# A change to a kernel

A Trainium2 kernel in raw Bass. Each change is traced through the code before it is run; then its result is given, and at the end why.

## The inputs

From the reference program:

~~~python
D_MODEL = 1024
BATCH = 1
SEQ = 1024
DEPTH = 1
MIX_WIDTH = D_MODEL
PLE_DIM = 256
DA_WIDTH = MIX_WIDTH // 2
DA_HEADS = 4
DA_V_DIM = DA_WIDTH // DA_HEADS
DA_HEAD_DIM = DA_V_DIM // 2
ROT_DIM = DA_HEAD_DIM // 4
ROPE_THETA = 500000.0
Q_BLOCK = 128
HG_WIDTH = MIX_WIDTH - DA_WIDTH
HG_HEADS = 4
HG_KEY_DIM = HG_WIDTH // HG_HEADS
HG_VAL_DIM = HG_WIDTH // HG_HEADS
CHUNK = 64
D_FF = 2816
CONV_WIDTH = 3
EPS = 1e-6
IN_SPLIT_SIZES = (
    DA_HEADS * 2 * DA_HEAD_DIM,
    DA_HEADS * 2 * DA_HEAD_DIM,
    DA_HEADS * DA_V_DIM,
    HG_HEADS * HG_KEY_DIM,
    HG_HEADS * HG_KEY_DIM,
    HG_HEADS * HG_KEY_DIM,
    HG_HEADS * HG_VAL_DIM,
    HG_HEADS * HG_VAL_DIM,
)
IN_COLS = sum(IN_SPLIT_SIZES)
IN_SPLIT_POINTS = tuple(int(c) for c in np.cumsum(IN_SPLIT_SIZES)[:-1])
HEAD_DIM = 64
CONV_HEADS = 4
ATTN_HEADS = 8
SGU_HEADS = 4
CONV_W = CONV_HEADS * HEAD_DIM
ATTN_W = ATTN_HEADS * HEAD_DIM
SGU_W = SGU_HEADS * HEAD_DIM
D_MIX = CONV_W + ATTN_W + SGU_W
def setup_inputs(seed=0):
    out = dict(first_inputs(seed))
    for name, value in second_inputs(seed + 1).items():
        if name != "x":
            out[name + "_2"] = value
    return out
def setup_inputs(seed=0):
    import zlib
    import numpy as np
    out = dict(_drawn_inputs(seed))
    spreads = {}
    factors = {'lam_q1': 64.0,
     'hg_lb_gamma': 3.104,
     'ffn_conv_b': 5.149,
     'norm_ple_g': 6.537,
     'q_norm_g_2': 5.144,
     'k_norm_g_2': 7.132,
     'sgu_norm_g_2': 6.376,
     'sgu_b_2': 4.696,
     'norm3_g_2': 36.358}
    for name, (base, spread) in spreads.items():
        noise = np.random.default_rng([zlib.crc32(name.encode()), seed]).standard_normal(out[name].shape)
        drawn = base * np.exp(spread * noise) if base else spread * noise
        out[name] = jnp.asarray(drawn.astype(out[name].dtype))
    for name, factor in factors.items():
        out[name] = (out[name] * factor).astype(out[name].dtype)
    return out
~~~

## The kernel

This version passes the check below. Parts that the changes do not touch are left out, as marked.

~~~python
import itertools
from contextlib import ExitStack
import numpy as np
import concourse.bass as bass
from concourse import mybir
F32 = mybir.dt.float32
F32R = mybir.dt.float32r
I32 = mybir.dt.int32
ALU = mybir.AluOpType
ACT = mybir.ActivationFunctionType
AX_X = mybir.AxisListType.X
P = 128
T = 1024
HALF = 512
KT = 8
# ... lines 16 to 20 left out
LEVELS = 7
# ... lines 22 to 24 left out
TWO_PI = 2.0 * np.pi
# ... lines 26 to 34 left out
NVEC = _at
DER = {}
# ... lines 37 to 39 left out
    DER[_name] = _at
    _at += _n
NDER = _at
U_DA = 0
U_HG = U_DA + 3 * HEADS
U_OUT = U_HG + 5 * HEADS
# ... lines 46 to 75 left out
B_OF = ("T4", "T1", "T3", "B11", "T2", "B21", "B22")
# ... lines 77 to 112 left out
        self.before = [max([m for m in range(n) if self.slot[m] == self.slot[n]], default=None)
                       for n in range(self.entries)]
# ... lines 115 to 185 left out
MAGIC = 1.5 * 2.0**23
_c2 = np.floor((TWO_PI - 6.28125) * 2.0**20) / 2.0**20
TURN = (6.28125, float(_c2), float(np.float32(TWO_PI - 6.28125 - _c2)))
def half_no(u, hf):
    return 2 * u + hf + 1
# ... lines 191 to 193 left out
def filling(u0, n, slots, nk=KT, first=0, end=None):
    steps = [(u, hf, k) for u in range(u0, u0 + n) for hf in range(2) for k in range(nk)][first:end]
# ... lines 196 to 200 left out
def da_slots(h):
    if h + 1 < HEADS:
        return filling(*da_fill(h), 3 * KT + 3)
    steps = filling(*da_fill(h), 1)[0]
    return [[steps.pop(0) for _ in range(n)] for n in (1, 1, 0) + (1, 2, 1) * (KT - 1) + (1, 1, 0)]
def da_calm(u):
    h, n = divmod(u - U_DA - 6, 3)
    if h + 1 < HEADS:
        return KT * h + (3, 6, 8)[n], KT * h + (4, 7, 9)[n]
    return ((KT * h + 5, KT * h + 6), (KT * h + 8, KT * h + 8))[n]
def hg_fill(h):
    return (U_HG + 5 * (h + 1), 3)
def hg_slots(h):
    steps = filling(*hg_fill(h), 1)[0]
# ... lines 215 to 217 left out
def out_fill():
    steps = filling(U_OUT, KT, 1, HEADS, 0, 51)[0]
# ... lines 220 to 227 left out
def sb_slots(p):
# ... lines 229 to 231 left out
    steps = filling(*sb_fill(p), 1)[0]
# ... lines 233 to 235 left out
def bass_two_blocks(nc, io):
    ctx = ExitStack()
    with ctx:
        def at(name, cols, off, dt=F32, parts=P):
            shape = [parts, *cols] if isinstance(cols, tuple) else [parts, cols]
            return nc.alloc_sbuf_tensor_at(name, shape, dt, offset=SBUF_BASE + off)
        def sem(name):
            return ctx.enter_context(nc.semaphore(name))
        KB = 1024
        a_hi = at("a_hi", (KT, T), 0, F32R)
        a_lo = at("a_lo", (KT, T), 32 * KB, F32R)
# ... lines 247 to 250 left out
        w_raw = at("w_raw", (2, T), 160 * KB)
        w_hi = at("w_hi", (2, T), 168 * KB, F32R)
        w_lo = at("w_lo", (2, T), 176 * KB, F32R)
        rstd = at("rstd", T, 184 * KB)
        TMP = 188 * KB
        pad_a = at("pad_a", (2, 1032), TMP)
        sq = at("sq", (2, 1032), TMP)
        c_buf = at("c_buf", T, TMP + 8256)
        ss = at("ss", T, TMP + 8256 + 4096)
        CST = TMP + 8256 + 8192
        ident = at("ident", P, CST)
        cst = at("cst", 104, CST + 512)
        vec = at("vec", NVEC, CST + 928)
        VEC_END = CST + 928 + (4 * NVEC + 31) // 32 * 32
        der = at("der", NDER, VEC_END)
        SM_END = VEC_END + (4 * NDER + 31) // 32 * 32
        rows = at("rows", (2, 16), SM_END)
# ... lines 268 to 270 left out
        one = cst[:, 0:1]
        invf = cst[:, 4:5]
        lower_rows, upper_rows = cst[:, 72:104], cst[:, 56:88]
        heads = (cst[:, 24:56], cst[:, 8:40])
        S0 = 64 * KB
# ... lines 276 to 282 left out
        dq = [at("dq_even", (2, T), S0), at("dq_odd", (2, T), 144 * KB)]
        dqs = [[at(f"dqs{m}_even", T, (152 + 4 * m) * KB, F32R) for m in range(2)],
               [at(f"dqs{m}_odd", T, TMP + 8256 + 4096 * m, F32R) for m in range(2)]]
        dkk = [[at(f"dkk{m}_even", T, S0 + (53 + 4 * m) * KB, F32R) for m in range(2)],
               [at(f"dkk{m}_odd", T, TMP + 4096 * m, F32R) for m in range(2)]]
        dkl = [at("dkl_even", T, S0 + 4 * KB, F32R), at("dkl_odd", T, 148 * KB, F32R)]
        dqz = [at("dqz0", T, S0 + 28 * KB, F32R), at("dqz1", T, S0 + 36 * KB, F32R)]
        dv = at("dv", T, S0 + 8 * KB)
        dvt = at("dvt", (KT, P), S0 + 12 * KB)
        de0 = at("de0", (2, T), S0 + 16 * KB)
        de1 = at("de1", T, S0 + 24 * KB)
# ... lines 294 to 302 stand in the diff
        hq = [at("hq_even", T, S0), at("hq_odd", T, TMP)]
        hz = [[at("hzf_even", T, S0 + 4 * KB), at("hzb_even", T, S0 + 8 * KB)],
              [at("hzf_odd", T, TMP + 4 * KB), at("hzb_odd", T, TMP + 8256 + 4096)]]
# ... lines 306 to 315 left out
        hmask = at("hmask", (LEVELS, P), TMP + 8256, I32)
# ... lines 317 to 336 left out
        past = at("past", T, TMP)
        ctri = at("ctri", P, TMP + 4 * KB)
# ... lines 339 to 408 left out
        ps = ctx.enter_context(nc.psum_tensor("ps", [P, 8, HALF], F32))
        def banks(a, n=2):
            return ps[:, a:a + n, :].rearrange("p a b -> p (a b)")
# ... lines 412 to 414 left out
        hidden = [nc.dram_tensor(f"hidden{ff.turn}", (ff.n_mids, P, 7, HALF), F32, kind="Internal").ap()
# ... lines 416 to 418 left out
        vec_in = sem("vec_in")
        param_in = sem("param_in")
        w_in = [sem(f"w_in{s}") for s in range(2)]
        w_hi_done = sem("w_hi_done")
        w_split = sem("w_split")
        acc_full = sem("acc_full")
        acc_free = sem("acc_free")
# ... lines 426 to 428 left out
        h_hi = sem("h_hi")
        h_lo = sem("h_lo")
        sq_ready = sem("sq_ready")
        ss_ready = sem("ss_ready")
# ... lines 433 to 443 left out
        rstd_ready = sem("rstd_ready")
        dve_step = sem("dve_step")
        act_step = sem("act_step")
# ... lines 447 to 456 stand in the diff
        z_in = sem("z_in")
        swap_dma = sem("swap_dma")
        der_ready = sem("der_ready")
        lam_mm = sem("lam_mm")
        lam_exp = sem("lam_exp")
        swapped = sem("swapped")
        qk_ready = sem("qk_ready")
# ... lines 464 to 549 left out
        qk_high = sem("qk_high")
        a_free = sem("a_free")
        qk_low = sem("qk_low")
        e_mm = sem("e_mm")
        e_out = sem("e_out")
# ... lines 555 to 561 stand in the diff
                    sp_.dma_start(w_raw[:, k, :], io["w_mix"][k]).then_inc(w_in[k], 16)
                elif k == 2:
# ... lines 564 to 584 stand in the diff
                if i:
                    sp_.wait_ge(qk_ready, 2 * h + 1)
                elif h > 1:
                    sp_.wait_ge(st_sum, N_DA + h - 1)
                else:
                    sp_.wait_ge(qk_ready, 2)
                for r in (0, 64):
                    sp_.dma_start(ang[r:r + 8, :], dq[h % 2][r + 8:r + 16, t, :]).then_inc(swap_dma, 16)
                    sp_.dma_start(ang[r + 8:r + 16, :], dq[h % 2][r:r + 8, t, :]).then_inc(swap_dma, 16)
            def pad_queries(h):
                sp_.wait_ge(qk_high, 4 * h + 4)
                sp_.wait_ge(scored, 2 * KT * h)
                for m in range(2):
                    r = slice(64 * m, 64 * m + 64)
                    sp_.dma_start(dqz[m][r, :].bitcast(F32), dqs[h % 2][m][r, :].bitcast(F32)).then_inc(z_in, 16)
            def spread_factors(n):
# ... lines 601 to 603 left out
                sp_.wait_ge(fac_out, 16 * (i + 1))
                sp_.wait_ge(mix_ready, i)
                if i >= HEADS:
# ... lines 607 to 613 stand in the diff
                load_mix(U_DA + 3 * h + 4)
                if h > 1:
                    spread_factors(N_DA + h - 2)
                swap_rows(h, 1)
                load_mix(U_DA + 3 * h + 5)
                pad_queries(h)
                load_mix(U_DA + 3 * h + 6)
            spread_factors(N_DA + HEADS - 2)
            def weights(name, u0, n, cols=(T, T), first=0, skip=0):
                src = io[name]
                def load(i, s, u):
                    sp_.wait_ge(w_split, u - 1)
                    sp_.dma_start(w_raw[:, s, 0:cols[s]],
                                  src[bass.ds(2 * i + s + skip, 1), :, 0:cols[s]].rearrange("u p n -> (u p) n")
                                  ).then_inc(w_in[s], 16)
# ... lines 629 to 692 left out
            def store_hidden(ff, m):
                sp_.wait_ge(hid_comb, ff.mid0 + m + 1)
                dst = hidden[ff.turn][m]
# ... lines 696 to 770 left out
            def spread_qk_factors(p):
# ... lines 772 to 775 left out
                for t in range(2):
                    for hh in range(2):
                        src = qk_factors[p - 1, :, 2 * t + hh, :].rearrange("(o r) c -> o r c", o=1)
                        sp_.dma_start(spread_qk[64 * hh:64 * hh + 64, t, :].rearrange("p (r c) -> p r c", r=4),
                                      src.to_broadcast([64, 4, T // 4])).then_inc(qk_fac_in, 16)
            for u in range(U_SB, U_OUT2):
# ... lines 782 to 784 left out
                sp_.wait_ge(w_split, u - 1)
                sp_.dma_start(w_raw[:, u % 2, :], io["w_mix2"][u - U_SB]).then_inc(w_in[u % 2], 16)
# ... lines 787 to 791 left out
        def _(pool):
            pool.memset(der[:, DER["zero"]:DER["zero"] + 1], 0.0).then_inc(der_ready, 1)
            pool.wait_ge(der_ready, 1)
# ... lines 795 to 800 stand in the diff
                def one_unit(u, s, turn, high_there, calm=None):
                    if not high_there:
                        if calm:
                            pool.wait_ge(w_ready, calm[0])
                        pool.wait_ge(w_in[s], 16 * (turn + 1))
                        pool.wait_ge(acc_full, half_no(u - 2, 1))
                        nc.gpsimd.tensor_tensor(w_hi[:, s, 0:cols[s]], w_raw[:, s, 0:cols[s]],
                                                zero.to_broadcast([P, cols[s]]), ALU.add).then_inc(w_hi_done, 1)
                    pool.wait_ge(w_hi_done, u + 1)
                    if calm:
                        pool.wait_ge(w_ready, calm[1])
# ... lines 812 to 824 stand in the diff
                            one_unit(u0 + 2 * i + s, s, u0 // 2 + i, False)
            def split_ahead(u):
                s = u % 2
                pool.wait_ge(w_in[s], 16 * (u // 2 + 1))
                pool.wait_ge(acc_full, half_no(u - 2, 1))
                nc.gpsimd.tensor_tensor(w_hi[:, s, :], w_raw[:, s, :], zero.to_broadcast([P, T]),
                                        ALU.add).then_inc(w_hi_done, 1)
                pool.wait_ge(w_hi_done, u + 1)
                nc.gpsimd.tensor_tensor(w_lo[:, s, :], w_raw[:, s, :], w_hi[:, s, :].bitcast(F32),
                                        ALU.subtract).then_inc(w_split, 1)
            def sums_of_squares(q, k):
                pool.wait_ge(sq_ready, q + k + 1)
                if k:
                    pool.wait_ge(ss_ready, q + k)
                else:
                    pool.wait_ge(ss_zero, 1)
                nc.gpsimd.tensor_tensor(ss[:, :], ss[:, :], sq[:, k % 2, 0:T], ALU.add).then_inc(ss_ready, 1 if k < 5 else 3)
# ... lines 842 to 856 left out
            def feed_forward(ff, of, u0):
# ... lines 858 to 936 left out
                                combine(m, sums_of)
                for h in range(2):
# ... lines 939 to 945 stand in the diff
            feed_forward(FF1, of1, U_PLE)
            split(U_PLE + 2, U_SB - U_PLE)
# ... lines 948 to 950 left out
            split(U_SB + 4, U_OUT2 - U_SB - 4)
            lows_and_sums(FF2, U_OUT2, T, Q_2)
            feed_forward(FF2, of2, U_PLE2)
            split(U_PLE2 + 2, KT - 2)
        @block.tensor
        def _(pe):
            mm = nc.tensor.matmul
            def k_step(u, hf, k, s, hi, lo, nk, bank=None, free=None, at_=None):
                bank = hf if bank is None else bank
                n = k if at_ is None else at_
                if n == 0 and hf == 0:
                    pe.wait_ge(w_split, u + 1)
                if n == 0 and free is not None:
                    pe.wait_ge(acc_free, free)
                elif n == 0 and bank == hf and not (isinstance(u, int) and half_no(u, hf) <= 2):
                    pe.wait_ge(acc_free, half_no(u, hf) - 2)
                cols = slice(hf * HALF, hf * HALF + HALF)
                wh, wl = w_hi[:, s, k * P:(k + 1) * P], w_lo[:, s, k * P:(k + 1) * P]
                mm(ps[:, bank, :], wh, hi[:, k, cols], start=(n == 0), stop=False)
                mm(ps[:, bank, :], wh, lo[:, k, cols], start=False, stop=False)
                last = mm(ps[:, bank, :], wl, hi[:, k, cols], start=False, stop=(n == nk - 1))
                if n == nk - 1:
                    last.then_inc(acc_full, 1)
                return last
            def gemm_half(u, hf, s, hi, lo, nk, wait_k=None, first=0, end=None):
                for k in range(first, nk if end is None else end):
                    if wait_k:
                        wait_k(k)
                    k_step(u, hf, k, s, hi, lo, nk)
# ... lines 980 to 982 left out
            def fill_out(slot):
                for u, hf, k in slot:
# ... lines 985 to 994 left out
                    cols = slice(hf * HALF, hf * HALF + HALF)
# ... lines 996 to 1001 left out
            def gated_half(u, hf, k):
# ... lines 1003 to 1007 left out
                cols = slice(hf * HALF, hf * HALF + HALF)
# ... lines 1009 to 1038 left out
            def row_sums(*sources, first=0, more=False):
                for n, src in enumerate(sources):
                    ends = n + 1 == len(sources)
                    for half, ones in enumerate((lower_rows, upper_rows)):
                        for r in range(4):
                            c = 2 * r + half
                            last = mm(ps[32 * r:32 * r + 32, 7, first:first + P], ones, src[:, c * P:(c + 1) * P],
                                      start=half == 0 and n == 0, stop=half == 1 and ends and not more,
                                      skip_group_check=True)
                if more:
                    for r in range(4):
                        last = mm(ps[32 * r:32 * r + 32, 7, first:first + P], guard[:, 32 * r:32 * r + 32],
                                  ident[:, :], start=False, stop=True, skip_group_check=True)
                last.then_inc(st_sum, 1)
# ... lines 1053 to 1069 left out
            def product_step(ff, of, q, i, j, bank, start, stop, done):
# ... lines 1071 to 1073 left out
                hi, lo = of.block(B_OF[i], j, 0), of.block(B_OF[i], j, 1)
# ... lines 1075 to 1096 left out
            def downward(ff, of, g, at_):
# ... lines 1098 to 1106 left out
                for jj, m in enumerate(ms):
# ... lines 1108 to 1110 left out
                    hi, lo = (of.ring[n % 3][t][:, jj, :] for t in range(2))
# ... lines 1112 to 1154 left out
            def feed_forward(ff, of, u_last, n_stat, ss_count):
# ... lines 1156 to 1174 left out
                if ff.turn == 0:
                    pe.wait_ge(acc_free, half_no(u_last, 1))
                    row_bcast(n_stat, 2)
                product(ff, of, 0, 6)
                if ff.turn:
                    pe.wait_ge(ss_ready, ss_count)
                    pe.wait_ge(sq_ready, ss_count)
                    row_sums(ss, of2.square[0], of2.square[1])
                for q in range(1, ff.n_pairs):
                    for i in range(7):
                        product(ff, of, q, i)
                        if q == 1 and i == 0 and ff.turn:
                            pe.wait_ge(acc_free, half_no(u_last, 1))
                            row_bcast(n_stat, 2)
                embed(ff, 0)
                for g in range(len(ff.groups)):
# ... lines 1191 to 1215 stand in the diff
                t = slice(qt * P, (qt + 1) * P)
                if g:
                    pe.wait_ge(exp_done, 2 * (g - 1) + m + 1)
                for hf in range(2):
                    mm(ps[:, 2 + 2 * m + hf, :], dqs[h % 2][m][:, t], dkk[h % 2][m][:, hf * HALF:(hf + 1) * HALF],
                       start=True, stop=False)
                for hf in range(2):
                    last = mm(ps[:, 2 + 2 * m + hf, :], dqz[m][:, t], dkl[h % 2][:, hf * HALF:(hf + 1) * HALF],
                              start=False, stop=True)
                last.then_inc(scored, 1)
            def turn_weights(h, qt, r):
# ... lines 1227 to 1230 left out
                for c in range(4):
                    last = nc.tensor.transpose(ps[:, 6, c * P:(c + 1) * P],
                                               de0[:, g % 2, (4 * r + c) * P:(4 * r + c + 1) * P],
                                               ident[:, :])
                last.then_inc(w_tr, 1)
            def weigh(h, qt, r):
# ... lines 1237 to 1240 left out
                for c in range(4):
                    last = mm(ps[:, 7, (qt % 4) * P:(qt % 4 + 1) * P], dvt[:, 4 * r + c, :],
                              dwt[:, r, c * P:(c + 1) * P], start=(r == 0 and c == 0), stop=(r == 1 and c == 3))
                last.then_inc(o_mm if r else o_half, 1)
            def values_turned(h):
# ... lines 1246 to 1264 stand in the diff
                pe.wait_ge(qk_low, 2 * h + 2)
                pe.wait_ge(z_in, 32 * (h + 1))
                if h == 0:
                    pe.wait_ge(qk_ready, 2)
# ... lines 1269 to 1385 left out
            def embedding(n, q0, h0, u0, turn):
# ... lines 1387 to 1410 left out
                steps = [(0, 0), (0, 1), (1, 0), (1, 1)] + [(hf, k) for k in range(2, KT) for hf in range(2)]
# ... lines 1412 to 1579 left out
        def _(dve):
            tt = nc.vector.tensor_tensor
            ts = nc.vector.tensor_scalar
            stt = nc.vector.scalar_tensor_tensor
            steps = [0]
            def step(ins):
                ins.then_inc(dve_step, 1)
                steps[0] += 1
                dve.wait_ge(dve_step, steps[0])
            def col(name, j=0, n=1):
                return vec[:, bass.ds(VEC[name] + j, n)]
            def dcol(name, j=0, n=1):
                return der[:, bass.ds(DER[name] + j, n)]
# ... lines 1593 to 1597 left out
            def leave_half(u, hf, dst, bank=None):
                dve.wait_ge(acc_full, half_no(u, hf))
                tt(dst[:, hf * HALF:(hf + 1) * HALF], ps[:, hf if bank is None else bank, :], rstd[:, hf * HALF:(hf + 1) * HALF],
                   ALU.mult).then_inc(acc_free, 1)
# ... lines 1602 to 1621 left out
            def row_inverse(n, scale):
                dve.wait_ge(st_sum, n + 1)
                ts(rsm[:, :], ps[:, 7, 0:P], scale, EPS, ALU.mult, ALU.add).then_inc(st_var, 1)
                dve.wait_ge(st_root, n + 1)
                nc.vector.reciprocal(rsm[:, :], rsm[:, :]).then_inc(st_inv, 1)
            def da_guard(h):
                if h:
                    dve.wait_ge(st_sum, N_DA + h)
                sums = dsum[:, h % 2, 0, :].rearrange("p (c o) -> p c o", o=1).to_broadcast([P, KT, 16])
                stt(guard[:, :].rearrange("p (c r) -> p c r", c=KT), sums, P * EPS, sums, ALU.mult,
                    ALU.mult).then_inc(guarded, 1)
            def da_inverse(h):
                dve.wait_ge(st_sum, N_DA + h + 1)
                ts(rsm[:, :], ps[:, 7, 0:P], 1.0 / P, None, ALU.mult).then_inc(st_var, 1)
# ... lines 1636 to 1656 stand in the diff
                step(ts(dcol("qn"), col("qn"), 0.125, None, ALU.mult))
                step(tt(dcol("lamp"), col("lam", 0), col("lam", 1), ALU.mult))
                tt(dcol("lamp", 1), col("lam", 2), col("lam", 3), ALU.mult).then_inc(lam_ready, 1)
                step(tt(dcol("lb", 0, 8), col("gamma0", 0, 8), col("gamma1", 0, 8), ALU.max))
                step(tt(dcol("g0", 0, 8), col("gamma0", 0, 8), dcol("lb", 0, 8), ALU.subtract))
                tt(dcol("g1", 0, 8), col("gamma1", 0, 8), dcol("lb", 0, 8), ALU.subtract).then_inc(g_ready, 1)
            def bounds():
                dve.wait_ge(lam_exp, 1)
                step(tt(dcol("g1", 0, 8), dcol("g0", 0, 8), dcol("g1", 0, 8), ALU.add))
                step(nc.vector.reciprocal(dcol("g1", 0, 8), dcol("g1", 0, 8)))
                step(tt(dcol("lb", 0, 8), dcol("g0", 0, 8), dcol("g1", 0, 8), ALU.mult))
# ... lines 1668 to 1698 stand in the diff
                dve.wait_ge(scored, 2 * g + m + 1)
                step(nc.vector.reduce_max(rows[:, m, 0:1], banks(2 + 2 * m), AX_X))
                if g:
                    dve.wait_ge(exp_done, 2 * (g - 1) + m + 1)
                ts(rows[:, m, 1:2], rows[:, m, 0:1], -0.125, None, ALU.mult).then_inc(max_ready, 1)
            def combine(h, qt):
                g = KT * h + qt
                r = g % 2
                dve.wait_ge(exp_done, 2 * g + 2)
                step(nc.vector.reciprocal(rows[:, r, 5:6], dsum[:, h % 2, 1, qt:qt + 1]))
                step(stt(rows[:, r, 6:7], rows[:, r, 5:6], dcol("neg_lam"), dsum[:, h % 2, 0, qt:qt + 1],
# ... lines 1710 to 1726 stand in the diff
                else:
                    tt(qk, qk, other, ALU.add).then_inc(qk_ready, 1)
                    dve.wait_ge(qk_ready, 2 * h + 2 - t)
            def low(h, t, m):
                dve.wait_ge(qk_high, 4 * h + 2 * (1 - t) + m + 1)
                r, o = slice(64 * m, 64 * m + 64), slice(64 * (1 - m), 64 * (1 - m) + 64)
                hi = (dkk if t else dqs)[h % 2][m][r, :].bitcast(F32)
                ins = tt(dkl[h % 2][r, :] if t else dqs[h % 2][m][o, :], dq[h % 2][r, t, :], hi, ALU.subtract)
                if m:
                    ins.then_inc(qk_low, 1)
            def da_norm(h):
# ... lines 1738 to 1749 stand in the diff
                slots = da_slots(h)
                if h + 1 < HEADS:
                    next_ = [dq[(h + 1) % 2][:, 0, :], dv[:, :], dq[h % 2][:, 1, :] if h + 2 < HEADS else hq[0][:, :]]
# ... lines 1753 to 1811 left out
            for h in range(HEADS):
# ... lines 1813 to 1823 left out
                def decay_pairs(l):
                    src, first = decays(l)
                    dst, to = decays(l + 1)
# ... lines 1827 to 1834 left out
                for d in range(2):
# ... lines 1836 to 1841 left out
                    ins = tt(hqd[:, 1 - d, :], hqh[:, :], hf_[:, d, :], ALU.mult)
# ... lines 1843 to 1881 left out
                def put(l, g):
                    i = 15 * h + 1 + 2 * l + g
                    dve.wait_ge(att_put, i - 1 if l or g else i)
                    mask = hmask[:, l, :].rearrange("p (o t) -> p o t", o=1).to_broadcast([P, 4, P])
# ... lines 1886 to 1910 left out
                for d in range(2):
# ... lines 1912 to 1916 left out
                    for a, c in zip(order[:-1], order[1:]):
                        kv = ps[:, 4 + a // 4, (a % 4) * P:(a % 4 + 1) * P]
                        dst = hk[:, d, c * P:(c + 1) * P]
                        if a == order[0]:
                            ins = nc.vector.tensor_copy(dst, kv)
                        else:
                            ins = stt(dst, hk[:, d, a * P:(a + 1) * P],
# ... lines 1924 to 2191 left out
            def embedding(u0, turn, rs):
# ... lines 2193 to 2197 left out
                for k in range(KT):
# ... lines 2199 to 2206 left out
                    for hf in range(2):
                        c = slice(hf * HALF, (hf + 1) * HALF)
                        dve.wait_ge(pg_sig, 2 * (KT * turn + k) + hf + 1)
                        ins = tt(c_buf[:, c], emb[k][:, c], pad_a[:, 0, c], ALU.mult)
# ... lines 2211 to 2378 left out
        def _(act):
            def av(out, in_, f, **kw):
                return nc.scalar.activation(out, in_, f, **kw)
            steps = [0]
            def step(ins):
                ins.then_inc(act_step, 1)
                steps[0] += 1
                act.wait_ge(act_step, steps[0])
# ... lines 2387 to 2391 left out
            def dcol(name, j=0, n=1):
                return der[:, DER[name] + j:DER[name] + j + n]
            def prep(q, k, gain, xk):
                av(a_hi[:, k, :], xk, ACT.Copy, scale=gain).then_inc(h_hi, 1)
                if q + k >= 2:
                    act.wait_ge(ss_ready, q + k - 1)
                av(sq[:, k % 2, 0:T], xk, ACT.Square).then_inc(sq_ready, 1)
            def head_sqrt(n):
                act.wait_ge(st_var, n + 1)
                av(hsm[:, :], hsm[:, :], ACT.Sqrt).then_inc(st_root, 1)
            def row_sqrt(n, src=rsm[:, :]):
                act.wait_ge(st_var, n + 1)
                av(src, src, ACT.Sqrt).then_inc(st_root, 1)
            def keep_rstd(n, bank=5):
                act.wait_ge(st_bc, bc_no(n))
                av(rstd[:, :], banks(bank), ACT.Copy).then_inc(rstd_ready, 1)
            def gammas():
                act.wait_ge(g_ready, 1)
# ... lines 2410 to 2418 stand in the diff
                av(turn_[n][:, :], turn_[n][:, :], ACT.Sin).then_inc(cs_ready, 1)
            def first_high(k):
                act.wait_ge(x_in[k], 16)
                av(a_hi[:, k, :], x[:, k, :], ACT.Copy, scale=col("norm_mix", k)).then_inc(h_hi, 1)
            def first_square(k):
# ... lines 2424 to 2429 stand in the diff
            for k in range(2):
# ... lines 2431 to 2445 stand in the diff
                act.wait_ge(max_ready, 2 * g + m + 1)
                if m == 0 and g >= 2:
                    act.wait_ge(w_tr, 2 * (g - 1))
                if m == 1 and g:
                    act.wait_ge(w_ready, g)
                av(de1[:, :] if m else de0[:, g % 2, :], banks(2 + 2 * m), ACT.Exp, scale=0.125,
                   bias=rows[:, m, 1:2], accum_out=dsum[:, h % 2, m, qt:qt + 1]).then_inc(exp_done, 1)
            def turned(h, qt, r):
# ... lines 2454 to 2457 left out
                av(dwt[:, r, :], ps[:, 6, :], ACT.Copy).then_inc(wt_ready, 1)
                if r == 0 and qt == 4:
                    output_half(h, 0)
            def output_half(h, hf):
                act.wait_ge(o_mm, KT * h + 4 * hf + 4)
                av(mix[:, h, hf * HALF:(hf + 1) * HALF], ps[:, 7, :], ACT.Copy).then_inc(o_out, 1)
            def high_q(h, m):
                act.wait_ge(qk_ready, 2 * h + 2)
                r = slice(64 * m, 64 * m + 64)
                av(dqs[h % 2][m][r, :], dq[h % 2][r, 0, :], ACT.Copy).then_inc(qk_high, 1)
# ... lines 2468 to 2474 stand in the diff
                if h:
                    act.wait_ge(o_mm, KT * h)
                av(dvt[:, :, :], banks(4).rearrange("p (c e) -> p c e", c=KT), ACT.Copy).then_inc(v_ready, 1)
            for m in range(2):
                high_k(0, m)
# ... lines 2480 to 2485 stand in the diff
            for h in range(HEADS):
                value_rows(h)
# ... lines 2488 to 2613 left out
            def entry_high(ff, of, e):
# ... lines 2615 to 2628 left out
                else:
                    jj = ff.depth_of[q] if what == "down" else 0
                    part = {E_A11: 0, E_A12: 1, E_A22: 3}.get(i)
# ... lines 2632 to 2944 left out
def constants():
    f = np.float32
    ident = np.eye(P, dtype=f)
    cst = np.zeros((P, 104), f)
    cst[:, 0] = 1.0
    cst[:64, 1] = 1.0
    cst[64:, 2] = 1.0
    cst[:, 72:88] = 1.0
    cst[:64, 24:32] = 1.0
    cst[64:, 32:40] = 1.0
# ... lines 2955 to 2966 stand in the diff
    past[:, T - P:] = t >= s
# ... lines 2968 to 2974 stand in the diff
    from concourse.bass_utils import run_bass_kernel_spmd
    v = {k: np.asarray(a) for k, a in inputs.items()}
# ... lines 2977 to 2980 left out
    def cols(a, n):
        return np.ascontiguousarray(np.asarray(a).reshape(n, P).T)
    def feature_major(a, n):
        return np.ascontiguousarray(a.T.reshape(n, P, -1).transpose(1, 0, 2))
# ... lines 2985 to 2989 left out
    vecs = {
# ... lines 2991 to 2994 left out
        "qn": cols(np.tile(v["q_norm_g_2"][0], 2), 1), "kn": cols(np.tile(v["k_norm_g_2"][0], 2), 1),
# ... lines 2996 to 3033 left out
    io = {k: nc.dram_tensor(f"in_{k}", a.shape, mybir.dt.from_np(a.dtype), kind="ExternalInput").ap()
          for k, a in arrays.items()}
    io["out"] = nc.dram_tensor("out_x", (P, KT, T), F32, kind="ExternalOutput").ap()
# ... lines 3037 to 3040 left out
~~~

## The check

Each version is built for the chip and then run in the instruction-level simulator with its race detector on. The run must end, and the outputs must be finite and agree with the reference within bounds. A version can fail by a data race, a semaphore race, a deadlock, NaN or inf, wrong values, a read of memory that it has not written, or a refusal by the build. The simulator fills memory that was never written with NaN and refuses most reads of bytes that still belong to an earlier tile.

## Change 1, to the kernel above

~~~diff
--- before.py
+++ after.py
@@ -294,9 +294,13 @@
         dwt = at("dwt", (2, HALF), S0 + 32 * KB)
         cosm = at("cosm", T, S0 + 40 * KB)
         sinm = at("sinm", T, S0 + 44 * KB)
-        swapm = at("swapm", P, S0 + 48 * KB)
         ang = at("ang", T, S0 + 49 * KB)
         ang2 = at("ang2", 64, S0 + 53 * KB)
+        ang0 = at("ang0", 64, S0 + 53 * KB + 256)
+        angt = at("angt", 64, S0 + 53 * KB + 512)
+        third_hi = at("third_hi", T, S0 + 24 * KB, F32R)
+        third_lo = at("third_lo", T, S0 + 32 * KB, F32R)
+        other_q = dvt[:, :, :].rearrange("p c e -> p (c e)")
         posi = at("posi", 64, S0 + 57 * KB, mybir.dt.int32)
         turn_ = [at("turn_sin", 64, S0 + 58 * KB), at("turn_cos", 64, S0 + 58 * KB + 256),
                  at("turn_neg", 64, S0 + 58 * KB + 512)]
@@ -447,10 +451,10 @@
         x_done = sem("x_done")
         xf_ready = sem("xf_ready")
         pos_in = sem("pos_in")
+        pool_step = sem("pool_step")
         ang_ready = sem("ang_ready")
         cs_ready = sem("cs_ready")
         cs_clear = sem("cs_clear")
-        swap_in = sem("swap_in")
         cs_out = sem("cs_out")
         cs_in = sem("cs_in")
         z_clear = sem("z_clear")
@@ -555,7 +559,6 @@
         block = ctx.enter_context(nc.Block())
         @block.sync
         def _(sp_):
-            sp_.dma_start(vec[:, :], io["vec"]).then_inc(vec_in, 16)
             for k in range(KT):
                 sp_.dma_start(x[:, k, :], io["x"][:, k, :]).then_inc(x_in[k], 16)
                 if k < 2:
@@ -564,21 +567,24 @@
                     sp_.dma_start(posi[:, :], io["pos"]).then_inc(pos_in, 16)
                     sp_.dma_start(cst[:, :], io["cst"]).then_inc(param_in, 16)
                     sp_.dma_start(ident[:, :], io["ident"]).then_inc(param_in, 16)
-            sp_.dma_start(swapm[:, :], io["swap"]).then_inc(swap_in, 16)
             def load_mix(u):
                 sp_.wait_ge(w_split, u - 1)
                 sp_.dma_start(w_raw[:, u % 2, :], io["w_mix"][u]).then_inc(w_in[u % 2], 16)
-            for u in range(2, 4):
+            for u in range(2, 5):
                 load_mix(u)
             for n, order in enumerate((2, 0, 1)):
                 sp_.wait_ge(cs_ready, n + 1)
                 sp_.dma_start(rope[order].rearrange("f (b t) -> (f b) t", t=64), turn_[order][:, :]
                               ).then_inc(cs_out, 16)
-            sp_.wait_ge(cs_clear, 2)
+            sp_.wait_ge(cs_clear, 3)
             sp_.wait_ge(cs_out, 48)
             for n, m, r in ((2, sinm, 0), (0, sinm, 8), (2, sinm, 64), (0, sinm, 72), (1, cosm, 0),
                             (1, cosm, 8), (1, cosm, 64), (1, cosm, 72)):
                 sp_.dma_start(m[r:r + 8, :], rope[n]).then_inc(cs_in, 16)
+            sp_.wait_ge(acc_free, half_no(U_DA, 1))
+            for r in (0, 64):
+                sp_.dma_start(ang[r:r + 8, :], dq[0][r + 8:r + 16, 1, :]).then_inc(swapped, 16)
+                sp_.dma_start(ang[r + 8:r + 16, :], dq[0][r:r + 8, 1, :]).then_inc(swapped, 16)
             def swap_rows(h, i):
                 t = 1 - i
                 sp_.wait_ge(acc_free, half_no(U_DA + 3 * h + i, 1))
@@ -607,7 +613,7 @@
                     sp_.wait_ge(decayed, 14 * (i - HEADS + 1))
                 sp_.dma_start((spread_g if i >= HEADS else spread)[:, :], factors[i].rearrange("(o c) t -> o (c t)", o=1).to_broadcast([P, T])
                               ).then_inc(fac_in, 16)
-            for u in range(4, 7):
+            for u in range(5, 7):
                 load_mix(u)
             for h in range(1, HEADS):
                 swap_rows(h, 0)
@@ -795,6 +801,8 @@
             zero = der[:, DER["zero"]:DER["zero"] + 1]
             pool.memset(sinm[:, :], 0.0).then_inc(cs_clear, 1)
             pool.memset(cosm[:, :], 1.0).then_inc(cs_clear, 1)
+            pool.memset(ang[:, :], 0.0).then_inc(cs_clear, 1)
+            pool.memset(other_q, 0.0).then_inc(cs_clear, 1)
             for m in range(2):
                 pool.memset(dqz[m][:, :].bitcast(F32), 0.0).then_inc(z_clear, 1)
             def split(u0, n, cols=(T, T)):
@@ -812,13 +820,8 @@
                     nc.gpsimd.tensor_tensor(w_lo[:, s, 0:cols[s]], w_raw[:, s, 0:cols[s]],
                                             w_hi[:, s, 0:cols[s]].bitcast(F32), ALU.subtract).then_inc(w_split, 1)
                 if u0 == 0:
-                    for s in range(2):
-                        one_unit(s, s, 0, True)
-                    with pool.Fori(1, n // 2, 1) as i:
-                        for s in range(2):
-                            one_unit(2 * i + s, s, i, False)
                     for u in range(n, U_HG + 5):
-                        one_unit(u, u % 2, u // 2, False, da_calm(u))
+                        one_unit(u, u % 2, u // 2, False, da_calm(u) if u > 5 else None)
                 else:
                     with pool.Fori(0, n // 2, 1) as i:
                         for s in range(2):
@@ -939,7 +942,36 @@
                     low(ff, ff.emb_entry(1, h), quarter[2 + h])
                 unit_low(u0)
                 unit_low(u0 + 1)
-            split(U_DA, 6)
+            pool_steps = [0]
+            def step(ins):
+                ins.then_inc(pool_step, 1)
+                pool_steps[0] += 1
+                pool.wait_ge(pool_step, pool_steps[0])
+            def table(n, off):
+                ts, tt = nc.gpsimd.tensor_scalar, nc.gpsimd.tensor_tensor
+                a, w, dst = ang0[:, :], ang2[:, :], turn_[n][:, :]
+                if n:
+                    pool.wait_ge(ang_ready, 2)
+                step(ts(w, a, float(np.float32(1.0 / TWO_PI)), off, ALU.mult, ALU.add))
+                step(ts(w, w, MAGIC, None, ALU.add))
+                step(ts(w, w, MAGIC, None, ALU.subtract))
+                for source, part in zip((a, dst, dst), TURN):
+                    step(ts(angt[:, :], w, part, None, ALU.mult))
+                    step(tt(dst, source, angt[:, :], ALU.subtract))
+                step(ts(dst, dst, float(off * TWO_PI), 3.1415925, ALU.add, ALU.min))
+                ts(dst, dst, -3.1415925, None, ALU.max).then_inc(ang_ready, 1)
+            def first_low(u, hi, lo):
+                pool.wait_ge(w_hi_done, u + 1)
+                nc.gpsimd.tensor_tensor(lo, w_raw[:, u % 2, :], hi.bitcast(F32), ALU.subtract).then_inc(w_split, 1)
+            pool.wait_ge(w_split, 1)
+            first_low(1, w_hi[:, 1, :], w_lo[:, 1, :])
+            pool.wait_ge(ang_ready, 1)
+            table(0, 0.0)
+            table(1, 0.25)
+            first_low(2, third_hi[:, :], third_lo[:, :])
+            for u in (3, 4):
+                first_low(u, w_hi[:, u % 2, :], w_lo[:, u % 2, :])
+            split(U_DA, 5)
             pool.wait_ge(w_split, U_OUT)
             split(U_OUT, KT, (HALF, HALF))
             lows_and_sums(FF1, U_OUTH, HALF, Q_FFN)
@@ -1191,25 +1223,56 @@
                     for at_ in range(7):
                         downward(ff, of, g, at_)
                 embed(ff, 1)
-            for k in range(KT + 2):
-                if k < KT:
-                    pe.wait_ge(h_lo, k + 1)
-                    for hf in range(2):
-                        k_step(0, hf, k, 0, a_hi, a_lo, KT, hf)
-                if k > 1:
-                    for hf in range(2):
-                        k_step(1, hf, k - 2, 1, a_hi, a_lo, KT, 2 + hf)
-                if k == KT:
-                    pe.wait_ge(param_in, 32)
-                    pe.wait_ge(ss_ready, KT)
-                    row_sums(ss)
+            def first_steps(u, k, free=None):
+                def pair(hf, i):
+                    t = slice(hf * HALF, (hf + 1) * HALF)
+                    w = slice(k * P, (k + 1) * P)
+                    mm(ps[:, 2 * u + hf, :], (w_hi, w_hi, w_lo)[i][:, u, w], (a_hi, a_lo, a_hi)[i][:, k, t],
+                       start=(k == 0 and i == 0), stop=False)
+                pe.wait_ge(w_hi_done, u + 1)
+                pe.wait_ge(h_hi, k + 1)
+                for hf in range(2):
+                    pair(hf, 0)
+                pe.wait_ge(h_lo, k + 1)
+                for hf in range(2):
+                    pair(hf, 1)
+                pe.wait_ge(w_split, u + 1)
+                for hf in range(2):
+                    pair(hf, 2)
+            def third_step(hf, k):
+                cols, w = slice(hf * HALF, hf * HALF + HALF), slice(k * P, (k + 1) * P)
+                out = ps[:, (4, 7)[hf], :]
+                mm(out, third_hi[:, w], a_hi[:, k, cols], start=(k == 0), stop=False)
+                mm(out, third_hi[:, w], a_lo[:, k, cols], start=False, stop=False)
+                last = mm(out, third_lo[:, w], a_hi[:, k, cols], start=False, stop=(k == KT - 1))
+                if k == KT - 1:
+                    last.then_inc(acc_full, 1)
+            def second_step(k):
+                for hf in range(2):
+                    k_step(1, hf, k, 1, a_hi, a_lo, KT, 2 + hf)
+            first_steps(0, 0)
+            for k in range(1, KT):
+                pe.wait_ge(h_lo, k + 1)
+                for hf in range(2):
+                    k_step(0, hf, k, 0, a_hi, a_lo, KT, hf)
+                if k == 1:
+                    first_steps(1, 0)
+                else:
+                    second_step(k - 1)
+            pe.wait_ge(param_in, 32)
+            pe.wait_ge(ss_ready, KT)
+            row_sums(ss)
+            second_step(KT - 1)
+            pe.wait_ge(w_split, U_DA + 3)
             for k in range(2):
-                k_step(2, 0, k, 0, a_hi, a_lo, KT, 4)
+                third_step(0, k)
             row_bcast(N_MIX, 5)
-            for k in range(2, KT):
-                k_step(2, 0, k, 0, a_hi, a_lo, KT, 4)
+            for hf in range(2):
+                for k in range(0 if hf else 2, KT):
+                    third_step(hf, k)
             pe.wait_ge(lam_ready, 1)
-            mm(ps[:, 7, 0:2], one[0:64, :].to_broadcast([64, P]), der[0:64, DER["lamp"]:DER["lamp"] + 2],
+            pe.wait_ge(rstd_ready, 1)
+            mm(ps[:, 5, 0:2], one[0:64, :].to_broadcast([64, P]), der[0:64, DER["lamp"]:DER["lamp"] + 2],
                start=True, stop=True).then_inc(lam_mm, 1)
             def scores(h, qt, m):
                 g = KT * h + qt
@@ -1246,19 +1309,10 @@
                 pe.wait_ge(acc_free, half_no(U_DA + 3 * h + 2, 1))
                 pe.wait_ge(exp_done, 2 * KT * h)
                 transposes(dv, 4, v_tr)
-            pe.wait_ge(swap_in, 16)
-            pe.wait_ge(rstd_ready, 1)
-            pe.wait_ge(lam_exp, 1)
-            for t in (1, 0):
-                pe.wait_ge(acc_free, half_no(U_DA + 1 - t, 1))
-                for hf in range(2):
-                    last = mm(ps[:, (2, 6)[t] + hf, :], swapm[:, :], dq[0][:, t, hf * HALF:(hf + 1) * HALF],
-                              start=True, stop=True)
-                last.then_inc(swapped, 1)
-            gemm_half(U_DA + 2, 1, (U_DA + 2) % 2, a_hi, a_lo, KT)
             for hf in range(2):
                 for k in range(KT):
-                    k_step(U_DA + 3, hf, k, 1, a_hi, a_lo, KT, hf, half_no(U_DA + 1 + hf, 1))
+                    k_step(U_DA + 3, hf, k, 1, a_hi, a_lo, KT, hf, half_no(U_DA, 1))
+            pe.wait_ge(lam_exp, 1)
             values_turned(0)
             for h in range(HEADS):
                 slots = da_slots(h)
@@ -1636,21 +1690,11 @@
             def da_root(h):
                 dve.wait_ge(st_root, N_DA + h + 1)
                 nc.vector.reciprocal(rsm[:, :], rsm[:, :]).then_inc(st_inv, 1)
-            def table(n, off):
-                a, w, dst = ang[:, 0:64], ang2[:, 0:64], turn_[n][:, :]
-                step(ts(w, a, float(np.float32(1.0 / TWO_PI)), off, ALU.mult, ALU.add))
-                step(ts(w, w, MAGIC, None, ALU.add))
-                step(ts(w, w, MAGIC, None, ALU.subtract))
-                step(stt(dst, w, -TURN[0], a, ALU.mult, ALU.add))
-                for part in TURN[1:]:
-                    step(stt(dst, w, -part, dst, ALU.mult, ALU.add))
-                step(ts(dst, dst, float(off * TWO_PI), 3.1415925, ALU.add, ALU.min))
-                ts(dst, dst, -3.1415925, None, ALU.max).then_inc(ang_ready, 1)
             def angles():
                 dve.wait_ge(pos_in, 16)
                 dve.wait_ge(param_in, 32)
-                step(nc.vector.tensor_copy(ang[:, 0:64], posi[:, :]))
-                step(ts(ang[:, 0:64], ang[:, 0:64], invf, None, ALU.mult))
+                step(nc.vector.tensor_copy(ang0[:, :], posi[:, :]))
+                ts(ang0[:, :], ang0[:, :], invf, None, ALU.mult).then_inc(ang_ready, 1)
             def products():
                 step(tt(dcol("fin_n1", 0, 8), col("final", 0, 8), col("norm1", 0, 8), ALU.mult))
                 step(ts(dcol("subln"), col("subln"), 1.0 - LAMBDA_INIT, None, ALU.mult))
@@ -1668,31 +1712,35 @@
                 step(ts(dcol("omlb", 0, 8), dcol("lb", 0, 8), -1.0, 1.0, ALU.mult, ALU.add))
                 step(stt(dcol("neg_lam"), dcol("lame", 1), LAMBDA_INIT, dcol("lame", 0), ALU.subtract,
                          ALU.subtract))
-            def first_sum(k):
-                dve.wait_ge(sq_ready, k + 1)
-                if k:
-                    dve.wait_ge(ss_ready, k)
-                tt(ss[:, :], ss[:, :], sq[:, k % 2, 0:T], ALU.add).then_inc(ss_ready, 1)
-            step(nc.vector.memset(ss[:, :], 0.0))
-            dve.wait_ge(vec_in, 16)
-            for k in range(KT):
+            def first_low(k):
                 dve.wait_ge(x_in[k], 16)
                 dve.wait_ge(h_hi, k + 1)
                 stt(a_lo[:, k, :], x[:, k, :], col("norm_mix", k), a_hi[:, k, :].bitcast(F32), ALU.mult,
                     ALU.subtract).then_inc(h_lo, 1)
-                if k:
-                    first_sum(k - 1)
+            def first_sum(k):
+                dve.wait_ge(sq_ready, k + 1)
+                if k == 1:
+                    tt(ss[:, :], sq[:, 0, 0:T], sq[:, 1, 0:T], ALU.add).then_inc(ss_ready, 2)
+                else:
+                    dve.wait_ge(ss_ready, k)
+                    tt(ss[:, :], ss[:, :], sq[:, k % 2, 0:T], ALU.add).then_inc(ss_ready, 1)
+            dve.wait_ge(vec_in, 16)
+            first_low(0)
+            dve.wait_ge(w_hi_done, 1)
+            tt(w_lo[:, 0, :], w_raw[:, 0, :], w_hi[:, 0, :].bitcast(F32), ALU.subtract).then_inc(w_split, 1)
+            first_low(1)
+            first_low(2)
+            angles()
+            first_sum(1)
+            for k in range(3, KT):
+                first_low(k)
+                first_sum(k - 1)
             first_sum(KT - 1)
-            angles()
-            table(0, 0.0)
             row_inverse(N_MIX, 1.0 / T)
-            table(1, 0.25)
             products()
             dve.wait_ge(rstd_ready, 1)
             leave(U_DA, dq[0][:, 1, :])
             leave(U_DA + 1, dq[0][:, 0, :], 0, 2)
-            bounds()
-            leave_half(U_DA + 2, 0, dv[:, :], 4)
             dve.wait_ge(cs_in, 128)
             def row_max(h, qt, m):
                 g = KT * h + qt
@@ -1710,17 +1758,19 @@
                          ALU.mult, ALU.mult))
                 stt(de0[:, r, :], de1[:, :], rows[:, r, 6:7], de0[:, r, :], ALU.mult,
                     ALU.add).then_inc(w_ready, 1)
+            def turn_first(t):
+                tt(de0[0:80, t, :], dq[0][0:80, t, :], cosm[0:80, :], ALU.mult).then_inc(dve_step, 1)
+                steps[0] += 1
             def rotate_first(t):
-                dve.wait_ge(swapped, 2 - t)
-                qk = dq[0][:, t, :]
-                step(tt(ang[:, :], banks((2, 6)[t]), sinm[:, :], ALU.mult))
-                step(tt(qk, qk, cosm[:, :], ALU.mult))
-                tt(qk, qk, ang[:, :], ALU.add).then_inc(qk_ready, 1)
+                other = ang[0:80, :] if t else other_q[0:80, :]
+                dve.wait_ge(swapped if t else swap_dma, 64)
+                step(tt(other, other, sinm[0:80, :], ALU.mult))
+                tt(dq[0][0:80, t, :], de0[0:80, t, :], other, ALU.add).then_inc(qk_ready, 1)
                 dve.wait_ge(qk_ready, 2 - t)
             def rotate(h, t, part):
                 qk, other = dq[h % 2][0:80, t, :], ang[0:80, :]
                 if part == 0:
-                    dve.wait_ge(swap_dma, 64 * (2 * (h - 1) + 2 - t))
+                    dve.wait_ge(swap_dma, 64 * (2 * h + 1 - t))
                     step(tt(other, other, sinm[0:80, :], ALU.mult))
                 elif part == 1:
                     step(tt(qk, qk, cosm[0:80, :], ALU.mult))
@@ -1738,12 +1788,17 @@
                 dve.wait_ge(fac_in, 16 * (h + 1))
                 stt(mix[:, h, :], mix[:, h, :], dcol("subln"), spread[:, :], ALU.mult,
                     ALU.mult).then_inc(mix_ready, 1)
+            turn_first(1)
+            turn_first(0)
+            leave_half(U_DA + 2, 0, dv[:, :], 4)
+            dve.wait_ge(dve_step, steps[0])
             rotate_first(1)
             rotate_first(0)
-            leave_half(U_DA + 2, 1, dv[:, :])
             for t in (1, 0):
                 for m in range(2):
                     low(0, t, m)
+            leave_half(U_DA + 2, 1, dv[:, :], 7)
+            bounds()
             leave(U_DA + 3, dq[1][:, 1, :])
             for h in range(HEADS):
                 u_next = da_fill(h)[0]
@@ -2410,9 +2465,9 @@
                 step(av(dcol("g0", 0, 8), dcol("g0", 0, 8), ACT.Exp))
                 step(av(dcol("g1", 0, 8), dcol("g1", 0, 8), ACT.Exp))
                 act.wait_ge(lam_mm, 1)
-                av(dcol("lame", 0, 2), ps[:, 7, 0:2], ACT.Exp).then_inc(lam_exp, 1)
+                av(dcol("lame", 0, 2), ps[:, 5, 0:2], ACT.Exp).then_inc(lam_exp, 1)
             def turns(n):
-                act.wait_ge(ang_ready, n + 1)
+                act.wait_ge(ang_ready, n + 2)
                 if n == 0:
                     av(turn_[2][:, :], turn_[0][:, :], ACT.Sin, scale=-1.0).then_inc(cs_ready, 1)
                     act.wait_ge(cs_ready, 1)
@@ -2424,6 +2479,7 @@
                 if k >= 2:
                     act.wait_ge(ss_ready, k - 1)
                 av(sq[:, k % 2, 0:T], x[:, k, :], ACT.Square).then_inc(sq_ready, 1)
+            act.dma_start(vec[:, :], io["vec"]).then_inc(vec_in, 16)
             act.wait_ge(der_ready, 1)
             av(rows[:, 0, 15:16], der[:, DER["zero"]:DER["zero"] + 1], ACT.Copy)
             act.wait_ge(vec_in, 16)
@@ -2431,15 +2487,31 @@
                 first_high(k)
                 act.wait_ge(w_in[k], 16)
                 av(w_hi[:, k, :], w_raw[:, k, :], ACT.Copy).then_inc(w_hi_done, 1)
+            def weights_high_first(u, dst):
+                act.wait_ge(w_in[u % 2], 16 * (u // 2 + 1))
+                if u > 2:
+                    act.wait_ge(acc_full, half_no(u - (2 if u == 3 else 4), 1))
+                av(dst, w_raw[:, u % 2, :], ACT.Copy).then_inc(w_hi_done, 1)
+            first_high(2)
             first_square(0)
-            for k in range(2, KT):
+            first_square(1)
+            for k in range(3, KT):
                 first_high(k)
                 first_square(k - 1)
             first_square(KT - 1)
+            weights_high_first(2, third_hi[:, :])
             turns(0)
+            turns(1)
+            av(rows[:, 0, 14:15], der[:, DER["zero"]:DER["zero"] + 1], ACT.Sqrt)
             row_sqrt(N_MIX)
+            weights_high_first(3, w_hi[:, 1, :])
             keep_rstd(N_MIX)
-            turns(1)
+            weights_high_first(4, w_hi[:, 0, :])
+            act.wait_ge(cs_clear, 4)
+            act.wait_ge(acc_free, half_no(U_DA + 1, 1))
+            for r in (0, 64):
+                act.dma_start(other_q[r:r + 8, :], dq[0][r + 8:r + 16, 0, :]).then_inc(swap_dma, 16)
+                act.dma_start(other_q[r + 8:r + 16, :], dq[0][r:r + 8, 0, :]).then_inc(swap_dma, 16)
             gammas()
             def exps(h, qt, m):
                 g = KT * h + qt
@@ -2468,7 +2540,8 @@
             def high_k(h, m):
                 act.wait_ge(qk_ready, 2 * h + 1)
                 r, o = slice(64 * m, 64 * m + 64), slice(64 * (1 - m), 64 * (1 - m) + 64)
-                av(dkk[h % 2][m][o, :], dq[h % 2][r, 1, :], ACT.Copy)
+                if h:
+                    av(dkk[h % 2][m][o, :], dq[h % 2][r, 1, :], ACT.Copy)
                 av(dkk[h % 2][m][r, :], dq[h % 2][r, 1, :], ACT.Copy).then_inc(qk_high, 1)
             def value_rows(h):
                 act.wait_ge(v_tr, h + 1)
@@ -2480,6 +2553,10 @@
             for m in range(2):
                 high_q(0, m)
             act.wait_ge(z_clear, 2)
+            for m in range(2):
+                r, o = slice(64 * m, 64 * m + 64), slice(64 * (1 - m), 64 * (1 - m) + 64)
+                act.wait_ge(qk_high, m + 1)
+                av(dkk[0][m][o, :], dkk[0][m][r, :].bitcast(F32), ACT.Copy)
             for m in range(2):
                 r = slice(64 * m, 64 * m + 64)
                 av(dqz[m][r, :], dq[0][r, 0, :], ACT.Copy).then_inc(z_in, 16)
@@ -2955,12 +3032,6 @@
     half = 8
     freq = f(500000.0) ** (-np.arange(half, dtype=f) / f(half))
     cst[:, 4] = np.repeat(freq, P // half)
-    swap = np.zeros((P, P), f)
-    for m in range(2):
-        for j in range(half):
-            a, b = 64 * m + j, 64 * m + half + j
-            swap[b, a] = 1.0
-            swap[a, b] = 1.0
     s = np.arange(P)[:, None]
     t = np.arange(P)[None, :]
     past = np.zeros((P, T), f)
@@ -2968,7 +3039,7 @@
     mask = np.zeros((P, LEVELS, P), np.int32)
     for l in range(LEVELS):
         mask[:, l] = ((s >> (l + 1)) == (t >> (l + 1))) & ((s >> l) != (t >> l))
-    return {"ident": ident, "cst": cst, "swap": swap, "past": past, "ctri": (t < s).astype(f), "hmask": mask,
+    return {"ident": ident, "cst": cst, "past": past, "ctri": (t < s).astype(f), "hmask": mask,
             "gmask": (s <= t).astype(f)}
 def kernel(**inputs):
     import concourse.bacc as bacc
~~~

### Trace

1. Hunks in order.
 - SBUF: `swapm` goes. `ang0`, `angt` appear at S0+53 KB+256/+512, `third_hi` at S0+24 KB, `third_lo` at S0+32 KB. `other_q` is a view of `dvt`.
 - Semaphores: `pool_step` in, `swap_in` out.
 - SP: the `vec` load moves to ACT. `load_mix` runs 2..4 early. `cs_clear` is awaited to 3. Four row-swap DMAs into `ang` raise `swapped` by 16 each.
 - Pool: two more memsets, `table`, `first_low` for units 1 to 4, and `split(U_DA, 5)`.
 - PE: `first_steps`, `third_step` (banks 4 and 7), lam product in bank 5, swap matmuls gone, unit 3 `free` changed.
 - DVE: `first_low`, `first_sum`, `turn_first`, `rotate_first`, bank 7 for unit 2 half 1, `bounds` later, `swap_dma` thresholds.
 - ACT: highs of units 2 to 4, swap DMAs for q, a Sqrt of zero, `dkk[0]` other halves copied from `dkk`.
 - Host: `swap` gone.

2. SBUF overlaps. `third_hi` covers S0+24..28 KB, which is `de1`; `third_lo` covers 32..36 KB, which is `dwt`. `dqz0` (28..32) and `dqz1` (36..40) stay clear of both. `de1` is written only after `scored`, a PE increment later in PE order than every `third_step`. PE matmuls complete in program order by the Trainium skill's TensorE page, so that reuse is ordered. `dwt` follows `w_tr`, later still. The table scratch lies in `dkk[0][0]` (53..57 KB), and `posi` and `turn_` in `dkk[0][1]`. `high_k(0, m)` waits `qk_ready` 1, behind `cs_in` 128, behind `cs_out` 48, behind all `cs_ready`, behind `ang_ready` 3. Pool and the rope stores are finished by then.

3. Weight semaphores. `w_hi_done`: ACT gives 1, 2 (units 0, 1), then 3, 4, 5; Pool gives 6 for unit 5. `w_split`: DVE gives 1; Pool does `pool.wait_ge(w_split, 1)` before unit 1 gives 2, then 3, 4, 5. No lower count can be supplied by the wrong engine.
 `load_mix(2)` waits 1, `load_mix(3)` 2, `load_mix(4)` 3, so each raw slot has been read for high and low. ACT unit 3 waits `w_in[1]` 32 and `acc_full` `half_no(1,1)` = 4; slot 1 is free. Unit 4 waits `w_in[0]` 48 and `acc_full` `half_no(0,1)` = 2. That suffices because unit 2 uses the third pair instead of slot 0. Unit 5: `w_in[1]` 48, `acc_full` 8. `da_calm` begins at u=6, which agrees with `if u > 5`.

4. First GEMM. `first_steps(0, 0)` opens banks 0 and 1 with start only at i=0; trips k=1..7 continue with start false. At k=1 `first_steps(1, 0)` opens banks 2 and 3; k=2 runs `second_step(1)`, k=7 `second_step(6)`, then `second_step(7)` closes. All eight k of both units occur once. `acc_full` reaches 2 in trip 7 and 4 after the row sums. The skipped n==0 waits are replaced by the explicit `w_split, u + 1`.

5. Sums without the `ss` memset: is `ss` read unwritten? `first_sum(1)` writes `sq0 + sq1` and adds 2. `first_square(2)` waits 1 and meets 2; `first_square(3)` waits 2, with `sq[1]` already read; `first_square(4)` waits 3, given by `first_sum(2)`. The last gives 8, which PE awaits. No deadlock on ACT: squares 0 and 1 precede `first_high(3)`, as DVE needs.

6. PSUM bank 7 carries row sums and then unit 2 half 1. DVE reads the sums in `row_inverse`, and `st_inv` follows that read through `st_var` and `st_root`. `third_step(1, ...)` comes after `row_bcast(N_MIX, 5)` on PE. The body of `row_bcast` is left out, but it consumes the inverse. Bank 5 is reused for lam after `pe.wait_ge(rstd_ready, 1)`, so ACT has copied banks 5 and 6. `values_turned(0)` writes banks 4 and 5 after `lam_exp` 1 and `acc_free` 6. Unit 3 in banks 0 and 1 waits `acc_free` 2, the two halves of unit 0, which are what those banks held. No collision remains.

7. Could this ordering lock? PE waits `w_split` 3 before `third_step`. That needs Pool after both tables and ACT unit 2 high. Pool's tables need `ang_ready` 1 from DVE `angles`, which waits only on inputs. ACT `turns(0)` waits 2 and `turns(1)` 3, matching Pool's increments. ACT unit 3 waits `acc_full` 4, which PE reaches before its `w_split` 3 wait; it precedes `keep_rstd` without closing a loop. SP stuck at `load_mix(4)` needs only `w_split` 3. ACT swap DMAs wait `cs_clear` 4 and `acc_free` 4, ahead of `gammas`; neither depends on `lam_exp`. DVE's `bounds` is now after work that does not need it, and PE's lam product waits on `products`, already issued. No cycle.

8. Pool tables. Each dependent operation goes through `step`, which the Trainium skill's GPSIMD page asks for only across cores; here it is stricter. The last operation of `table(0)` is covered by `ang_ready` 2. The reduction subtracts `TURN[0]*w`, `TURN[1]*w`, `TURN[2]*w` in the old order; the first parts are short, so the separate products lose nothing of note. Operands are all SBUF, legal for Pool.

9. Rotation of k and q. `ang` and `other_q` are zeroed (`cs_clear` third and fourth) before the DMAs fill rows 0..15 and 64..79, so rows 16..63 of `[0:80]` are not NaN. Can `cs_clear` 3 be met by the fourth memset? Each Pool core takes instructions in order, so the fourth cannot complete before the third. DMA sources: `acc_free` 2 for k, 4 for q. `turn_first` writes `de0`, and `dve.wait_ge(dve_step, steps[0])` covers both trips. `dq[0]` is overwritten only after `swapped` 64 or `swap_dma` 64, four full DMAs each, so their source reads are over.

10. `swap_dma` now has ACT and SP as producers. Could SP's increments meet DVE's 64? SP's `swap_rows(1, 0)` waits `qk_ready` 2, which DVE raises after its 64 wait. Later waits `64 * (2 * h + 1 - t)` are 128 and 192 for h=1: right. `ang` is rewritten after `qk_ready` 2 as well.

11. `other_q` against `dvt`: `value_rows(0)` follows `v_tr`, and PE's transposes follow `acc_free` 6, raised by the bank 7 leave after `rotate_first(0)` in DVE order. `de0` rewritten by exps likewise follows `scored`.

12. `dkk[0][m][o]` is now copied later. `dkl_even` sits on `dq[0][:,1]` and `low` overwrites it, so a late read of `dq` would be wrong. The new copy reads `dkk[0][m][r]` after `qk_high` m+1, so it is safe, and the rounded value is identical. PE waits `z_in` 32, raised by ACT operations after these copies on its strict FIFO.

13. Remaining: `vec` on the ACT queue keeps `vec_in` 16. `rows[:, 0, 14:15]` is not touched by the printed users. Other users of `swapped` in left-out lines cannot be seen.

14. Riskiest new access: `dvt` as `other_q` together with the shared `swap_dma`. It closes by the `acc_free` 6 chain and by `qk_ready` 2. No fault follows from the printed lines; a pass is forecast, with residual risk in left-out code.

Verdict before the run: it passes the check (chance of passing: 82 in 100).

### Result

The version failed with a data race.

~~~text
RaceCondition: Single-core race (core 0)
READ(dq_even_97) without proper synchronization with prior op WRITE(dq_even_97) which is DVE instruction #29, but this READ is only synchronized with DVE instructions through #27.
Prior Instruction I-18674 : DVE TensorTensor wait:S[acc_full]>=1 out=[dt.float32@dq_even_97_set+1024:[[2048, 128], [1, 512]]] in=[dt.float32@ps_set:[[4096, 128], [1, 512]], dt.float32@rstd_58_set:[[1024, 128], [1, 512]]] op=AluOpType.mult  update:S[acc_free]++1
Current Instruction I-18682 : DVE TensorTensor wait:S[cs_in]>=128 out=[dt.float32@de0_113_set+1024:[[2048, 80], [1, 1024]]] in=[dt.float32@dq_even_97_set+1024:[[2048, 80], [1, 1024]], dt.float32@cosm_116_set:[[1024, 80], [1, 1024]]] op=AluOpType.mult  update:S[dve_step]++1
~~~

## Trying a fix

The race is inside the Vector engine. The prior write is the first half of `leave(U_DA, dq[0][:, 1, :])`: it waits `acc_full` 1, fills 512 columns of row 1 of `dq_even`, raises `acc_free`, and is DVE instruction #29. The current instruction is the product of `turn_first(1)`, which reads all 1024 columns after `cs_in` 128 while DVE is ordered only through #27. The new order set this off: `rotate_first` used to wait `swapped`, which followed `acc_free`, before touching `dq[0]`, but `turn_first` runs ahead of that wait. The `cs_in` chain carries no count raised by those leaves. `turn_first(0)` has the same slip on row 0. Each product needs its own source's finished count: `acc_free` 2 for t=1 and 4 for t=0. Waiting inside `turn_first` mends both and keeps the early products ahead of the swap.

~~~diff
--- before.py
+++ after.py
@@ -1760,4 +1760,5 @@
                     ALU.add).then_inc(w_ready, 1)
             def turn_first(t):
+                dve.wait_ge(acc_free, half_no(U_DA + 1 - t, 1))
                 tt(de0[0:80, t, :], dq[0][0:80, t, :], cosm[0:80, :], ALU.mult).then_inc(dve_step, 1)
                 steps[0] += 1
~~~

For t=1 the wait is `half_no(U_DA, 1)` = 2, for t=0 `half_no(U_DA + 1, 1)` = 4; both counts come from leaves already issued on DVE, so no deadlock can arise. Increments of `acc_free` past 4 follow the waits on the same engine. The patch touches no memory. The remaining risk is a second fault hidden by this early stop, in the moved swap DMAs, the shared PSUM banks or left-out users of the changed semaphores. Chance of passing: 84 in 100.

The patched version passed the check.

The run confirms that the race in `turn_first(1)` is gone and that no further fault shows; the patched version was not run on a chip. It does not test the wait for t=0 alone. The patch cures the fault and keeps both products ahead of the swap waits. That each leave gives two counts is likely, since the body of `leave` is left out. One wait for 4 before `turn_first(1)` would also do.

## Why change 1 failed

The deciding rule is on the Trainium skill's VectorE page: the DRAIN does not make a same-engine read-after-write safe without a semaphore. Before the change the wait on `swapped`, which PE raised after its own wait on `acc_free`, protected the multiply by `cosm`. That page also measured one intervening DVE operation as removing the staleness. Here at least one stands between each write and its read, so harm on a chip is unclear.

The trace in hindsight. Step 9 went wrong. It gave "`acc_free` 2 for k, 4 for q" for the DMA sources and said that "`dve.wait_ge(dve_step, steps[0])` covers both trips", which checks the output of `turn_first` and never its input. The hunk list of step 1 names `turn_first` but not that the multiply by `cosm` leaves the shelter of the `swapped` wait. Step 14 is false where it says "No fault follows from the printed lines": the calls of `leave` and `turn_first` are printed, and no wait printed between them covers the writes to `dq[0]`.

Step 3 says that `acc_full` 4 frees slot 1 for unit 3 and 2 frees slot 0 for unit 4, which holds. Step 12 says "`dkl_even` sits on `dq[0][:,1]`", and the offsets agree: S0 + 4 KB is the second 4 KB of `dq_even`. Step 9's claim on `cs_clear` 3 rests on each Q7 core taking instructions in order, and the GPSIMD page supports it per core.

To carry over. When a change moves a DVE operation ahead of a wait on another engine's semaphore, check whether that wait also carried the order from an earlier DVE write to this read, since program order on DVE does not count as that order.
